# A change to a kernel

A Trainium2 kernel in Tile. Each change is traced through the code before it is run; then its result is given, and at the end why.

## The inputs

From the reference program:

~~~python
D_MODEL = 1024
BATCH = 1
SEQ = 256
DEPTH = 2
GRID_W = 64
CTX_LEN = 256
EPS = 1e-6
HEAD_DIM = 64
N_Q_HEADS = 8
N_KV_HEADS = 2
Q_PER_KV = N_Q_HEADS // N_KV_HEADS
ATTN_WIDTH = N_Q_HEADS * HEAD_DIM
KV_WIDTH = N_KV_HEADS * HEAD_DIM
WINDOW = 128
ATTN_BLOCK = 128
ROPE_THETA = 10000.0
AXIS_DIM = HEAD_DIM // 2
HG_HEADS = 4
HG_K = 64
HG_V = 64
HG_WIDTH = HG_HEADS * HG_V
HG_CHUNK = 64
GM_GROUPS = 4
GM_DIM = 64
GM_WIDTH = GM_GROUPS * GM_DIM
GM_CHUNK = 128
MIX_WIDTH = ATTN_WIDTH + HG_WIDTH + GM_WIDTH
IN_SPLITS = (ATTN_WIDTH, KV_WIDTH, KV_WIDTH, HG_WIDTH, HG_WIDTH, HG_WIDTH, HG_WIDTH, HG_WIDTH, GM_WIDTH, GM_WIDTH)
IN_WIDTH = ATTN_WIDTH + 2 * KV_WIDTH + 5 * HG_WIDTH + 2 * GM_WIDTH
FFN_DIM = 2816
N_EXPERTS = 8
TOP_K = 2
EXPERT_DIM = 3584
N_DENSE = (DEPTH + 1) // 2
N_MOE = DEPTH // 2
kernel_name = 'hybrid_hgrn2_swa_gmlp_moe_dit_block'
_drawn_inputs = setup_inputs
def setup_inputs(seed: int = 0) -> dict:
    key = jax.random.key(seed)
    ks = jax.random.split(key, 24)
    D = D_MODEL
    def nrm(k, shape, s):
        return jax.random.normal(k, shape, jnp.float32) * s
    return {
        'x': nrm(ks[0], (BATCH, SEQ, D), 1.0),
        'c': nrm(ks[1], (BATCH, D), 1.0),
        'ctx': nrm(ks[2], (BATCH, CTX_LEN, D), 1.0),
        'c_ctx': nrm(ks[3], (D,), 1.0),
        'w_ada': nrm(ks[4], (DEPTH, D, 6 * D), 0.5 * D ** -0.5),
        'b_ada': nrm(ks[5], (DEPTH, 6 * D), 0.02),
        'w_in': nrm(ks[6], (DEPTH, D, IN_WIDTH), D ** -0.5),
        'w_out': nrm(ks[7], (DEPTH, MIX_WIDTH, D), MIX_WIDTH ** -0.5),
        'q_norm_gain': 1.0 + nrm(ks[8], (DEPTH, HEAD_DIM), 0.02),
        'k_norm_gain': 1.0 + nrm(ks[9], (DEPTH, HEAD_DIM), 0.02),
        'attn_sink': nrm(ks[10], (DEPTH, N_Q_HEADS), 0.5),
        'hgrn_lower_bound': nrm(ks[11], (2, DEPTH, HG_WIDTH), 1.0),
        'hgrn_out_gain': 1.0 + nrm(ks[12], (DEPTH, HG_V), 0.02),
        'gmlp_w_s': nrm(ks[13], (DEPTH, GM_GROUPS, GM_CHUNK, GM_CHUNK), GM_CHUNK ** -0.5),
        'gmlp_b_s': 1.0 + nrm(ks[14], (DEPTH, GM_GROUPS, GM_CHUNK), 0.02),
        'gmlp_norm_gain': 1.0 + nrm(ks[15], (DEPTH, GM_WIDTH), 0.02),
        'ffn_w_gate': nrm(ks[16], (N_DENSE, D, FFN_DIM), D ** -0.5),
        'ffn_w_up': nrm(ks[17], (N_DENSE, D, FFN_DIM), D ** -0.5),
        'ffn_w_down': nrm(ks[18], (N_DENSE, FFN_DIM, D), FFN_DIM ** -0.5),
        'moe_router': nrm(ks[19], (N_MOE, D, N_EXPERTS), D ** -0.5),
        'moe_w_gate': nrm(ks[20], (N_MOE, N_EXPERTS, D, EXPERT_DIM), D ** -0.5),
        'moe_w_up': nrm(ks[21], (N_MOE, N_EXPERTS, D, EXPERT_DIM), D ** -0.5),
        'moe_w_down': nrm(ks[22], (N_MOE, N_EXPERTS, EXPERT_DIM, D), EXPERT_DIM ** -0.5),
    }
def setup_inputs(seed=0):
    import zlib
    import numpy as np
    out = dict(_drawn_inputs(seed))
    spreads = {}
    factors = {'q_norm_gain': 8.0,
     'k_norm_gain': 8.0,
     'attn_sink': 8.0,
     'hgrn_lower_bound': 3.62,
     'hgrn_out_gain': 8.0,
     'gmlp_b_s': 8.0,
     'gmlp_norm_gain': 8.0}
    for name, (base, spread) in spreads.items():
        noise = np.random.default_rng([zlib.crc32(name.encode()), seed]).standard_normal(out[name].shape)
        drawn = base * np.exp(spread * noise) if base else spread * noise
        out[name] = jnp.asarray(drawn.astype(out[name].dtype))
    for name, factor in factors.items():
        out[name] = (out[name] * factor).astype(out[name].dtype)
    return out
~~~

## The kernel

This version passes the check below. Parts that the changes do not touch are left out, as marked.

~~~python
from collections import deque
import numpy as np
from contextlib import ExitStack
import concourse.bass as bass
import concourse.tile as tile
from concourse import mybir
F32 = mybir.dt.float32
F32R = mybir.dt.float32r
U8 = mybir.dt.uint8
U32 = mybir.dt.uint32
I32 = mybir.dt.int32
AF = mybir.ActivationFunctionType
# ... lines 13 to 16 left out
P = 128
D = 1024
KD = 8
# ... lines 20 to 27 left out
LAT = (0, 1)
CTX = (2, 3)
TTS = (2, 3, 0, 1)
class Mem:
    def __init__(self):
        self.free = {4: deque(), 2: deque(), 1: deque()}
        self.used = {}
    def add(self, pool, kb, n, mark=""):
        self.free[kb].extend(pool.ring(1024 * kb, name=f"m{mark}{kb}_{i}") for i in range(n))
    def get(self, kb, shape, name, dt=F32):
        slot = self.free[kb].popleft()
        n = int(np.prod(shape[1:]))
        t = slot.tile([P, 256 * kb], dt, name=name)[:, :n]
        if len(shape) > 2:
            d = "abcd"[:len(shape) - 1]
            t = t.rearrange(f"p ({' '.join(d)}) -> p {' '.join(d)}", **{x: int(m) for x, m in zip(d, shape[1:])})
        self.used[id(t)] = kb, slot, t
        return t
    def room(self, kb, n):
        for _ in range(1 << 16):
            if len(self.free[kb]) >= n:
                return
            yield
        raise RuntimeError("no slot is ever freed")
    def put(self, *tiles):
        for t in tiles:
            kb, slot, _ = self.used.pop(id(t))
            self.free[kb].append(slot)
class Stream:
    def __init__(self, nc, plan, mem, raw, hl):
        self.nc, self.plan, self.mem = nc, plan, mem
# ... lines 59 to 64 left out
    def grow(self, raw, hl):
        free = self.mem.free[4]
        self.raw_free.extend(free.popleft() for _ in range(raw))
        self.hl_free.extend((free.popleft(), free.popleft()) for _ in range(hl))
    def close(self):
        for _, _, s in self.hl.values():
# ... lines 71 to 74 left out
    def load(self):
        while self.n_dma < len(self.plan) and self.raw_free:
            i = self.n_dma
            ap, w = self.plan[i]
            slot = self.raw_free.popleft()
            r = slot.tile([P, 1024], F32, name=f"raw{i}")
            self.raw[i] = r, slot
            self.nc.sync.dma_start(r[:, :w], ap)
            self.n_dma += 1
    def step(self):
# ... lines 85 to 89 left out
            self.hl[i] = [x.tile([P, 1024], F32R, name=f"{t}{i}") for x, t in zip(s, ("hi", "lo"))] + [s]
        h, l, _ = self.hl[i]
# ... lines 92 to 100 left out
        if self.part == 2 or whole:
# ... lines 102 to 104 left out
            self.raw_free.append(slot)
            self.load()
    def tick(self, n=1):
        for _ in range(n):
            if self.n_split < self.n_dma and (self.part or self.hl_free):
                self.step()
    def need(self, n=1):
        while self.n_done < self.n_out:
            self.hl_free.append(self.hl.pop(self.n_done)[2])
            self.n_done += 1
        while self.n_split < self.n_out + n:
            self.step()
        r = [self.hl[i][:2] for i in range(self.n_out, self.n_out + n)]
        self.n_out += n
        return r[0] if n == 1 else r
class Gen:
# ... lines 121 to 127 stand in the diff
        while gens:
            for g in list(gens):
                try:
                    next(g)
                except StopIteration:
                    gens.remove(g)
    @staticmethod
    def chain(*gens):
        for g in gens:
            yield from g
    @staticmethod
    def weave(*gens, n=8):
        gens = deque(gens)
        live = []
        while gens or live:
            while gens and len(live) < n:
                live.append(gens.popleft())
            for g in list(live):
                if next(g, Gen) is Gen:
# ... lines 147 to 152 stand in the diff
            yield
    def mm3(self, ps, lh, ll, rh, rl, start, stop):
        mm = self.nc.tensor.matmul
        i = mm(ps, lh, rh, start=start, stop=False, skip_group_check=True)
        mm(ps, ll, rh, start=False, stop=False, skip_group_check=True)
        mm(ps, lh, rl, start=False, stop=stop, skip_group_check=True)
        return i
    def small_rstd(self, ssq, inv, tag):
        nc, pl = self.nc, self.sm
        sh = list(ssq.shape)
        a, y, s, o = (pl.tile(sh, F32, tag=t, name=t, bufs=4) for t in ("rsa", "rsy", "rss", tag))
        nc.vector.tensor_scalar(a, ssq, inv, EPS, op0=ALU.mult, op1=ALU.add)
        self.act(y, a, AF.Ln)
        self.act(y, y, AF.Exp, scale=-0.5)
        nc.vector.tensor_tensor(s, y, y, op=ALU.mult)
        nc.vector.scalar_tensor_tensor(s, s, -0.5, a, op0=ALU.mult, op1=ALU.mult)
        nc.vector.scalar_tensor_tensor(o, s, 1.5, y, op0=ALU.add, op1=ALU.mult)
# ... lines 170 to 187 stand in the diff
        def ld(name, shape, src=None):
            t = cp.tile(shape, F32, name=name)
            nc.gpsimd.dma_start(t, A[name] if src is None else src)
            return t
        def bc(name, shape):
            ap = A[name]
            n = int(np.prod(shape[1:]))
            return ld(name, shape, bass.AP(tensor=ap.tensor, offset=ap.offset, ap=[[0, P], [1, n]]))
        self.bcol = ld("bcol", [P, 2, 48])
# ... lines 197 to 214 left out
        self.mods = [cp.tile([P, 48, 2], F32, name=f"mods{l}") for l in range(2)]
# ... lines 216 to 228 left out
        nc, mem = self.nc, self.mem
# ... lines 230 to 258 left out
    def ada_chunk(self, l, n, w=None):
        nc, mem = self.nc, self.mem
# ... lines 261 to 264 left out
        ps = self.psum("u")
# ... lines 266 to 274 left out
        yield from self.mem.room(2, 1)
        sb = mem.get(2, [P, 512], "adas")
        self.act(sb, ps, AF.Copy)
        self.done(ps)
        yield
        yield from self.avail("t")
# ... lines 281 to 285 left out
        m = self.mods[l][:, 4 * n:4 * n + 4, :]
        b = self.bcol[:, l, 4 * n:4 * n + 4]
        nc.vector.reduce_sum(m, p2.rearrange("p (c j r) -> p c r j", c=4, j=4)[:, :, 0:2, :], axis=AX.X)
        self.done(p2)
        nc.vector.tensor_tensor(m, m, b[:, :, None].to_broadcast([P, 4, 2]), op=ALU.add)
# ... lines 291 to 296 stand in the diff
        self.act(s, self.X[k], AF.Square)
        if k == 0:
            self.sq = s
        else:
            nc.vector.tensor_tensor(self.sq, self.sq, s, op=ALU.add)
            mem.put(s)
    def norm_mod(self, l, base):
        nc, mem = self.nc, self.mem
        X, mods, acc = self.X, self.mods[l], self.sq
        ps = self.psum("u")
        nc.tensor.matmul(ps, self.ones, acc, start=True, stop=True)
        a, y = mem.get(2, [P, T], "na"), mem.get(2, [P, T], "ny")
        nc.vector.tensor_scalar(a, ps, 1.0 / D, EPS, op0=ALU.mult, op1=ALU.add)
        self.done(ps)
        self.act(y, a, AF.Ln)
        self.act(y, y, AF.Exp, scale=-0.5)
        self.act(acc, y, AF.Square)
        nc.vector.scalar_tensor_tensor(a, a, -0.5, acc, op0=ALU.mult, op1=ALU.mult)
        nc.vector.scalar_tensor_tensor(y, a, 1.5, y, op0=ALU.add, op1=ALU.mult)
# ... lines 316 to 318 left out
        for k in range(KD):
            h = mem.get(4, [P, 2, T], f"hx{k}", F32R)
            self.hx.append(h)
            t = mem.get(2, [P, T], "nt")
            sl = [slice(256 * z, 256 * z + 256) for z in range(2)]
            sc = [mods[:, base + 8 + k, z:z + 1] for z in range(2)]
            sh = [mods[:, base + k, z:z + 1] for z in range(2)]
            if k % 2 == 0:
                for z, s in enumerate(sl):
                    nc.vector.scalar_tensor_tensor(t[:, s], X[k][:, s], sc[z], y[:, s], op0=ALU.mult, op1=ALU.mult)
                    self.act(h[:, 0, s], t[:, s], AF.Identity, bias=sh[z])
                for z, s in enumerate(sl):
                    nc.vector.scalar_tensor_tensor(h[:, 1, s], t[:, s], sh[z], h[:, 0, s].bitcast(F32),
                                                   op0=ALU.add, op1=ALU.subtract)
            else:
                nc.gpsimd.tensor_tensor(t, X[k], y, op=ALU.mult)
                for z, s in enumerate(sl):
                    self.act(t[:, s], t[:, s], AF.Identity, scale=sc[z], bias=sh[z])
                self.act(h[:, 0], t, AF.Copy)
                nc.vector.tensor_tensor(h[:, 1], t, h[:, 0].bitcast(F32), op=ALU.subtract)
# ... lines 339 to 345 stand in the diff
            tts = TTS if l == 0 or name in self.ALL1 else LAT
            ps, bank, first = {}, {}, None
            for tt in tts[::2]:
# ... lines 349 to 351 left out
            for kh in range(2):
                wh, wl = self.ws.need()
                wh, wl = (x.rearrange("p (k n) -> p k n", k=4) for x in (wh, wl))
                for tt in tts:
                    ts = slice(tt * P, tt * P + P)
                    for k in range(4):
# ... lines 358 to 360 left out
                                     kh == 1 and k == 3)
                        if new:
                            if tt % 2:
# ... lines 364 to 369 stand in the diff
                    self.ws.tick()
                    yield name
    def opened(self, name, l):
        st, mem = self.st, self.mem
        nq = 4 if l == 0 else 2
        if name == "gu":
            st["uv"] = [mem.get(4, [P, 2, 512], "uv") for _ in range(nq // 2)]
        elif name == "hff":
            st["k2"] = [mem.get(4, [P, 2, 512], "hk") for _ in range(2)]
# ... lines 379 to 382 left out
        elif name == "hi":
            st["v4"] = mem.get(4, [P, 4, 256], "hv")
        elif name == "hq":
            st["q4"] = mem.get(4, [P, 4, 256], "hq")
        elif name == "hg":
            st["gg"] = mem.get(4, [P, 4, 256], "hgg")
        elif name == "akv":
            st["kv"] = mem.get(4, [P, 4, 256], "akv")
        elif name == "aq0":
            st["aq"] = [mem.get(4, [P, 2, 512], "aq") for _ in range(nq // 2)]
    def uv(self, tt, h):
        return self.st["uv"][tt // 2][:, tt % 2, 256 * h:256 * h + 256]
    def aq(self, tt):
        return self.st["aq"][tt // 2][:, tt % 2]
    def silu(self, ps, o, c):
        nc = self.nc
        e = self.mem.get(1, [P, 256], "ge")
        self.act(e, ps, AF.Exp, scale=-1.0)
        nc.vector.tensor_scalar(e, e, BIG, None, op0=ALU.min)
        self.act(e, e, AF.Ln, bias=self.one)
        self.act(e, e, AF.Exp, scale=-1.0)
# ... lines 404 to 414 stand in the diff
        s = slice(256 * d, 256 * d + 256)
        e, g = mem.get(1, [P, 256], "ge"), mem.get(1, [P, 256], "gg")
        k = st["k", tt][:, s]
        self.act(e, ps, AF.Exp, scale=-1.0)
        nc.vector.tensor_scalar(e, e, BIG, None, op0=ALU.min)
        self.act(g, e, AF.Ln, bias=self.one)
        self.act(k, g, AF.Exp, scale=-1.0)
        nc.vector.tensor_tensor(k, k, e, op=ALU.mult)
        if l == 1:
            nc.vector.tensor_tensor(k, k, self.nlb[:, d], op=ALU.mult)
            nc.vector.tensor_tensor(e, e, self.lb1[:, d], op=ALU.mult)
            self.act(e, e, AF.Ln, bias=self.one)
            nc.vector.tensor_tensor(g, g, e, op=ALU.subtract)
        self.act(st["gh", tt][:, s], g, AF.Copy)
        nc.vector.tensor_tensor(st["gl", tt][:, s], g, st["gh", tt][:, s].bitcast(F32), op=ALU.subtract)
        mem.put(e, g)
    def evac_hi(self, l, tt, ps, name):
        v = self.st["v", tt] = self.st["v4"][:, tt]
        self.act(v, ps, AF.Copy)
# ... lines 434 to 436 left out
    def evac_hg(self, l, tt, ps, name):
        g = self.st["g", tt] = self.st["gg"][:, tt]
        self.silu(ps, g, 1.0)
        gv = g.rearrange("p (h d) -> p h d", h=4)
# ... lines 441 to 447 left out
        nc, st, mem = self.nc, self.st, self.mem
        gh, gl, k, v = (st[x, tt] for x in ("gh", "gl", "k", "v"))
        yield from self.avail("u")
        ps = self.psum("u")
# ... lines 452 to 458 left out
        self.act(kd, ps, AF.Exp, scale=-1.0)
# ... lines 460 to 477 left out
    def hgrn_step(self, d, tt, el):
        nc, st = self.nc, self.st
        kv = st["KV", tt][:, 2 * d:2 * d + 2]
        S = self.mem.get(1, [P, 2, P], f"S{d}")
        nc.gpsimd.memset(S, 0.0)
        prev = st.get(("S", d))
# ... lines 484 to 493 left out
    def hgrn_ctx_states(self):
        nc, st = self.nc, self.st
        E = {}
        for tt in CTX:
# ... lines 498 to 504 left out
            e = self.sm.tile([P, 4, 2], F32, tag="elc", name="elc", bufs=2)
            self.act(e, ps[:, :8].rearrange("p (a b) -> p a b", b=2), AF.Exp, scale=-1.0)
            self.done(ps)
# ... lines 508 to 515 left out
        for tt in CTX:
            self.mem.put(st["KV", tt])
    def hgrn_transposes(self, tt):
        nc, st = self.nc, self.st
        for kind in ("kf", "kb", "q"):
            yield from self.avail("t")
            ps = self.psum("t")
            src = st["q", tt] if kind == "q" else st["k", tt]
# ... lines 524 to 529 stand in the diff
            yield
    def hgrn_expo(self, tt, lv):
        nc, st = self.nc, self.st
        E = []
        for d in range(2):
            yield from self.avail("u")
# ... lines 536 to 542 left out
            yield from self.mem.room(2, 1)
            e = self.mem.get(2, [P, 2, 2, P], f"E{d}")
            self.act(e.rearrange("p l h t -> p h l t"), ps.rearrange("p (h l t) -> p h l t", h=2, l=2),
                     AF.Exp, scale=-1.0)
            self.done(ps)
            E.append(e)
        return E
    def hgrn_cum(self, tt, E):
        nc, st = self.nc, self.st
# ... lines 552 to 557 left out
    def hgrn_scores(self, tt):
        nc, st, mem = self.nc, self.st, self.mem
        yield from self.mem.room(2, 1)
        ST = st["ST", tt] = mem.get(2, [P, 2, 2, P], "ST")
        yield from self.mem.room(1, 1)
        ks = mem.get(1, [P, 256], "ks")
        dg = self.sm.tile([P, 4], F32, tag="dg", name="dg", bufs=2)
        nc.vector.tensor_tensor(ks, st["k", tt][:, :256], st["k", tt][:, 256:], op=ALU.add)
# ... lines 566 to 575 left out
        yield
        for n, lv in enumerate(order):
            if n < 3:
# ... lines 579 to 584 stand in the diff
                def v(x):
                    return x.rearrange("p (b c m) -> p b c m", c=2, m=m)
                e = [v(E[lv][d][:, j].rearrange("p h t -> p (h t)")) for d in range(2)]
                yield from self.mem.room(1, 2)
# ... lines 589 to 595 left out
                yield from self.avail("u", 2)
                pp = [self.psum("u") for _ in range(2)]
# ... lines 598 to 615 left out
    def hgrn_out(self, l, tt, Sin):
        nc, st, mem = self.nc, self.st, self.mem
# ... lines 618 to 635 left out
        ss = self.sm.tile([P, 4], F32, tag="hss", name="hss", bufs=2)
# ... lines 637 to 639 left out
        nc.vector.reduce_sum(ss, sq, axis=AX.X)
        rs = self.small_rstd(ss, 1.0 / 64, "hrs")
# ... lines 642 to 654 left out
    def hgrn(self, l):
        st, mem = self.st, self.mem
        st["Ss"] = []
        def states(tts, last):
            Sin = {}
            for d in range(2):
                for j, tt in enumerate(tts if d == 0 else tts[::-1]):
                    Sin[d, tt] = st.get(("S", d))
                    if j == 0 or not last:
                        self.hgrn_step(d, tt, st["el", d, tt])
            return Sin
        def outs(tts, Sin):
            return self.weave(*[self.hgrn_out(l, tt, [Sin[0, tt], Sin[1, tt]]) for tt in tts])
        if l == 0:
            yield from self.weave(self.hgrn_tile(2), self.hgrn_tile(3))
            mem.put(st["k2"][1])
            Sin = states(CTX, False)
            yield
            yield from self.weave(self.hgrn_tile(0), self.hgrn_tile(1), outs(CTX, Sin))
        else:
            yield from self.weave(self.hgrn_ctx_states(), self.hgrn_tile(0), self.hgrn_tile(1))
        mem.put(st["k2"][0])
        Sin = states(LAT, True)
        yield
        yield from outs(LAT, Sin)
        mem.put(st["v4"], st["q4"], st["gg"], *st["Ss"])
# ... lines 681 to 689 left out
    def attn_tables(self, l):
# ... lines 691 to 694 left out
        for ti in range(2):
            for z, g in enumerate((self.qgs, self.kg[:, l])):
# ... lines 697 to 699 left out
                gv = g.rearrange("p (a b c) -> p a b c", a=2, b=2)
                for b in range(2):
                    nc.vector.tensor_tensor(o[:, :, b], r[:, :, b], gv[:, :, 1 - b], op=ALU.mult)
    def attn_keys(self, l):
        nc, st, mem = self.nc, self.st, self.mem
        KT = st["KT"] = [mem.get(4, [P, 2, T], "KT", F32R) for _ in range(2)]
        ss = self.sm.tile([P, 4, 2], F32, tag="kss", name="kss")
        for tt in TTS:
            k = st["kv"][:, tt, :128].rearrange("p (h d) -> p h d", h=2)
            kk = mem.get(1, [P, 2, 64], "kk")
            nc.vector.tensor_tensor(kk, k, k, op=ALU.mult)
            nc.vector.reduce_sum(ss[:, tt, :], kk, axis=AX.X)
            mem.put(kk)
        rs = self.small_rstd(ss, 1.0 / 64, "krs")
        yield
        for tt in TTS:
            k = st["kv"][:, tt, :128].rearrange("p (h d) -> p h d", h=2)
            yield from self.mem.room(1, 1)
            kt = mem.get(1, [P, 2, 2, 64], "kk")
            kk, k2 = kt[:, 0], kt[:, 1]
            if tt in LAT:
                nc.vector.tensor_tensor(kk, k, self.rt[:, tt, 2][:, None, :].to_broadcast([P, 2, 64]), op=ALU.mult)
                self.swap_mul(k2, k, self.rt[:, tt, 3], 2)
                nc.vector.tensor_tensor(kk, kk, k2, op=ALU.add)
            else:
                nc.vector.tensor_tensor(kk, k, self.kg[:, l][:, None, :].to_broadcast([P, 2, 64]), op=ALU.mult)
            nc.vector.tensor_tensor(kk, kk, rs[:, tt, :, None].to_broadcast([P, 2, 64]), op=ALU.mult)
            yield from self.mem.room(2, 1)
            kd = mem.get(2, [P, 2, 2, 2, 64], "kdup", F32R)
            self.act(kd[:, 0], kk[:, :, None, :].to_broadcast([P, 2, 2, 64]), AF.Copy)
            nc.vector.tensor_tensor(kd[:, 1, :, 0], kk, kd[:, 0, :, 0].bitcast(F32), op=ALU.subtract)
            nc.vector.tensor_copy(kd[:, 1, :, 1], kd[:, 1, :, 0].bitcast(F32))
            yield
            yield from self.avail("t")
            ps = self.psum("t")
            for j in range(4):
                nc.tensor.transpose(ps[:, j * P:j * P + P],
                                    kd[:, j // 2, j % 2].rearrange("p a b -> p (a b)").bitcast(F32), self.ident)
            for z in range(2):
                self.act(KT[z][:, :, tt * P:tt * P + P], ps[:, 256 * z:256 * z + 256].rearrange("p (a b) -> p a b", a=2),
                         AF.Copy)
# ... lines 741 to 765 stand in the diff
            nc.vector.tensor_tensor(t1, q, self.rt[:, tt, 0][:, None, :].to_broadcast([P, 4, 64]), op=ALU.mult)
            self.swap_mul(t2, q, self.rt[:, tt, 1], 4)
            nc.vector.tensor_tensor(t1, t1, t2, op=ALU.add)
        else:
            nc.vector.tensor_tensor(t1, q, self.qgs[:, None, :].to_broadcast([P, 4, 64]), op=ALU.mult)
        nc.vector.tensor_tensor(t1, t1, rs, op=ALU.mult)
        yield from mem.room(4, 3)
        qt = mem.get(4, [P, 2, 512], "qt", F32R)
        qd, QT = qt[:, 0].rearrange("p (h z d) -> p h z d", h=4, z=2), qt[:, 1].rearrange("p (h t) -> p h t", h=4)
        self.act(qd[:, :, 0], t1, AF.Copy)
# ... lines 776 to 778 left out
        yield from self.avail("t")
        ps = self.psum("t")
        for j in range(4):
            nc.tensor.transpose(ps[:, j * P:j * P + P], qd[:, j].rearrange("p a b -> p (a b)").bitcast(F32), self.ident)
        self.act(QT, ps.rearrange("p (a b) -> p a b", a=4), AF.Copy)
        self.done(ps)
# ... lines 785 to 789 left out
        sm, nm, es = (self.sm.tile([P, 4], F32, tag=n, name=n, bufs=4) for n in ("asum", "anm", "aes"))
# ... lines 791 to 824 left out
        nc.vector.tensor_tensor(es, nm, self.sink[:, l, 4 * g:4 * g + 4], op=ALU.add)
        self.act(es, es, AF.Exp)
        nc.vector.tensor_tensor(es, es, sm, op=ALU.add)
        nc.vector.reciprocal(es, es)
        yield from self.mem.room(1, 1)
        o = mem.get(1, [P, 4, 64], "ao")
        nc.vector.tensor_tensor(o, po[:, :256].rearrange("p (h d) -> p h d", h=4),
                                es[:, :, None].to_broadcast([P, 4, 64]), op=ALU.mult)
        self.done(po)
        yield
        yield from self.avail("t")
# ... lines 836 to 841 left out
        yield
    def gmlp(self, l, tts):
        nc, st, mem = self.nc, self.st, self.mem
# ... lines 845 to 856 stand in the diff
            mem.put(sq)
            yield
        rs = self.small_rstd(ss[:, t0:t0 + n], 1.0 / 64, "grs")
        yield
        for tt in tts:
            g4 = self.uv(tt, 1).rearrange("p (g c) -> p g c", g=4)
            nc.vector.tensor_tensor(g4, g4, rs[:, tt - t0, :, None].to_broadcast([P, 4, 64]), op=ALU.mult)
            nc.vector.tensor_tensor(self.uv(tt, 1), self.uv(tt, 1), gm, op=ALU.mult)
            yield
            yield from self.avail("u")
            ps = self.psum("u")
            for g in range(4):
                cs = slice(64 * g, 64 * g + 64)
                nc.tensor.matmul(ps[:, cs], wt[:, g], self.uv(tt, 1)[:, cs], start=True, stop=True, skip_group_check=True)
            nc.vector.tensor_tensor(g4, ps[:, :256].rearrange("p (g c) -> p g c", g=4),
                                    self.bsT[:, l, :, None].to_broadcast([P, 4, 64]), op=ALU.add)
            self.done(ps)
            nc.vector.tensor_tensor(self.uv(tt, 0), self.uv(tt, 0), self.uv(tt, 1), op=ALU.mult)
            yield
            yield from self.avail("t")
            pt = self.psum("t")
            for j in range(2):
                nc.tensor.transpose(pt[:, j * P:j * P + P], self.uv(tt, 0)[:, j * P:j * P + P], self.ident)
            self.to_mix(6, tt, pt)
            yield
        mem.put(wt, gm, *st["uv"])
    def mixer(self, l, filler):
        mem = self.mem
        self.st = {}
        tts = TTS if l == 0 else LAT
        if l == 0:
            self.mix = self.mixt = [mem.get(4, [P, 2, T], "mix") for _ in range(4)]
        else:
            self.mixt = [mem.get(4, [P, 4, 256], "mix") for _ in range(2)]
            self.mix = [self.mixt[i // 2][:, 2 * (i % 2):2 * (i % 2) + 2] for i in range(4)]
# ... lines 892 to 924 stand in the diff
        self.st["done"] = True
    KORD = (6, 7, 4, 5, 0, 1, 2, 3)
    def split_mix(self, l, ks):
        nc, mem = self.nc, self.mem
        for k in ks:
            if l == 0:
                t = mem.get(4, [P, 2, T], f"mx{k}", F32R)
                self.mxt.append(t)
            elif k % 2 == 0:
                t2 = mem.get(4, [P, 2, 2, 256], f"mx{k}", F32R)
                self.mxt.append(t2)
            m = self.mx[k] = t if l == 0 else t2[:, k % 2]
            s = self.mix[k // 2][:, k % 2]
            self.act(m[:, 0], s, AF.Copy)
            nc.vector.tensor_tensor(m[:, 1], s, m[:, 0].bitcast(F32), op=ALU.subtract)
    def out_proj0(self):
        for d in range(8):
# ... lines 942 to 944 left out
            for j, k in enumerate(self.KORD):
# ... lines 946 to 950 left out
    def residual(self, col, d, ps, square=True):
# ... lines 952 to 959 left out
    def ffn(self):
        nc, mem, hx = self.nc, self.mem, self.hx
# ... lines 962 to 1042 left out
        nc, mem = self.nc, self.mem
        ps = self.psum("u")
# ... lines 1045 to 1054 left out
    def router_scaled(self):
        nc = self.nc
        self.rsc = self.sm.tile([P, KD, 8], F32, tag="rsc", name="rsc", bufs=1)
        nc.vector.tensor_tensor(self.rsc, self.router, self.mods[1][:, 32:40, 0:1].to_broadcast([P, KD, 8]), op=ALU.mult)
        ps = self.psum("t")
        for k in range(KD):
            self.mm(ps, ps[:, :8], self.mods[1][:, 24 + k, 0:1].to_broadcast([P, P]), self.router[:, k], k == 0, k == 7)
        self.shr = self.sm.tile([P, 8], F32, tag="shr", name="shr", bufs=1)
        nc.vector.tensor_copy(self.shr, ps[:, :8])
        self.done(ps)
    def moe_prep(self, ga, sh, sc):
        nc, sm, mem, xt = self.nc, self.sm, self.mem, self.xt
# ... lines 1067 to 1069 left out
        ss, lg = t_("mss", [P, 2]), t_("lg", [P, 2, 8])
# ... lines 1071 to 1075 left out
        rs = []
# ... lines 1077 to 1081 left out
        for tt in LAT:
# ... lines 1083 to 1118 left out
        chain = nc.vector.tensor_copy(rk, pr[:, :24].rearrange("p (a b) -> p a b", a=3))
# ... lines 1120 to 1130 left out
        for tt in LAT:
# ... lines 1132 to 1141 left out
        nc, mem = self.nc, self.mem
        oh = mem.get(4, [P, 2, ne, P], "oh", F32R)
        for tt in LAT:
# ... lines 1145 to 1183 left out
        nc, mem = self.nc, self.mem
        (xh, xl), ohT, gs, done = xg
        py = [self.psum("mm") for i in range(2)]
# ... lines 1187 to 1234 left out
        for tt in LAT:
# ... lines 1236 to 1250 left out
    def moe_rest_expert(self, one):
        nc, A, mem = self.nc, self.A, self.mem
        cols = [self.sm.tile([P, 2, 8], F32, tag=f"col{i}", name=f"col{i}", bufs=1) for i in range(3)]
# ... lines 1254 to 1284 left out
    def plan(self):
        A = self.A
# ... lines 1287 to 1310 left out
    def done(self, *banks):
        for b in banks:
            self.banks[self.kind[id(b)]].append(b)
    def avail(self, kind, n=1):
        for _ in range(1 << 16):
            if len(self.banks[kind]) >= n:
                return
            yield
        raise RuntimeError("no bank is ever freed")
    def mm(self, bank, out, lhsT, rhs, start, stop):
        i = self.nc.tensor.matmul(out, lhsT, rhs, start=start, stop=stop, skip_group_check=True)
        if start and id(bank) in self.last:
            self.after(i, self.last[id(bank)])
        self.last[id(bank)] = i
    def ada(self, chunks):
        for l, n in chunks:
            yield from self.ada_chunk(l, n)
    def build(self):
        nc, tc, A = self.nc, self.tc, self.A
        with ExitStack() as ctx:
            cp = ctx.enter_context(tc.tile_pool(name="const", bufs=1))
            self.sm = ctx.enter_context(tc.tile_pool(name="small", bufs=2))
# ... lines 1333 to 1337 left out
            ps = ctx.enter_context(tc.tile_pool(name="ps", bufs=1, space=PSUM))
# ... lines 1339 to 1344 left out
            self.sil = cp.tile([P, KD, 32], F32, name="sil")
# ... lines 1346 to 1349 left out
            self.ws.load()
            w += [self.ada_load(0, n) for n in (1, 3)]
            nc.gpsimd.memset(self.sil, 0.0)
            self.act(self.sil[:, :, 0:2], cT, AF.Silu)
            self.load_consts(cp)
            self.lnexp()
# ... lines 1356 to 1359 left out
            for i, n in enumerate((0, 2, 1, 3)):
                self.run(self.ada_chunk(0, n, w[i]))
                if i == 1:
                    for _ in range(4):
                        next(nm)
            self.run(nm)
            mem.put(*self.Xt)
            self.load_masks()
            def filler0():
# ... lines 1369 to 1377 stand in the diff
            if self.dbg: self.dbg_mix("mix0")
            if self.stop == "mix0": return c1.close()
# ... lines 1380 to 1401 stand in the diff
                self.split_mix(1, self.KORD[:4])
                yield
                yield from self.out_early(rows["ga"])
# ... lines 1405 to 1409 left out
            mem.free[2].clear()
            mem.free[1].clear()
            c1.close()
            more = ctx.enter_context(tc.tile_pool(name="more", bufs=1, side="right"))
            mem.add(more, 4, N4B, "x")
            self.ws.grow(RAW2 - RAW1, SP2 - SP1)
            self.ws.load()
# ... lines 1417 to 1428 left out
    def moe_layer(self):
        nc, tc, mem = self.nc, self.tc, self.mem
# ... lines 1431 to 1434 left out
        for e in range(0, NE, 2):
            bg = self.moe_gather(e + 2, 2, 0, xg, *srg) if e + 2 < NE else iter(())
            for i, _ in enumerate(self.chain(self.moe_expert(xg[e], self.ws.need),
# ... lines 1438 to 1441 left out
            for _ in bg:
                pass
# ... lines 1444 to 1449 left out
        for tt in LAT:
            for z in range(2):
                s = slice(512 * z, 512 * z + 512)
                self.nc.sync.dma_start(self.out[tt * P:tt * P + P, s], self.xt[tt][:, s])
# ... lines 1454 to 1461 stand in the diff
    Mf = np.zeros((P, 8, P), np.float32)
    Mb = np.zeros((P, 8, P), np.float32)
    mask = np.zeros((P, 7, P), np.float32)
    for lv in range(7):
# ... lines 1466 to 1468 left out
        Mf[:, lv] = np.where(right, (r >= mid) & (r <= j), (r > j) & (r < mid))
        Mb[:, lv] = np.where(right, (r >= mid) & (r < j), (r >= j) & (r < mid))
# ... lines 1471 to 1473 left out
    rev = np.stack([r > j, r < j], 1).astype(np.float32)
    band = np.zeros((P, 2, P), np.float32)
    band[:, 0] = np.where(j <= r, 0.0, NEG)
    band[:, 1] = np.where(j >= r, 0.0, NEG)
    pos = np.arange(256)
    inv = (10000.0 ** (-np.arange(0, 32, 2, dtype=np.float32) / 32)).astype(np.float32)
    ar = (pos // 64).astype(np.float32)[:, None] * inv
    ac = (pos % 64).astype(np.float32)[:, None] * inv
    cos = np.concatenate([np.cos(ar), np.cos(ar), np.cos(ac), np.cos(ac)], 1)
    sin = np.concatenate([-np.sin(ar), np.sin(ar), -np.sin(ac), np.sin(ac)], 1)
    rope = np.stack([cos, sin], 1).reshape(2, P, 2, 64).transpose(1, 0, 2, 3)
    f = lambda a: np.ascontiguousarray(a, dtype=np.float32)
    return dict(Mf=f(Mf), Mb=f(Mb), lmask=f(mask), rev=f(rev), band=f(band),
                rope=f(rope), ident=np.eye(P, dtype=np.float32),
                iota=f(np.broadcast_to(np.arange(256), (P, 256))),
                tri=f(r < j))
def _layout(inp):
    g = {k: np.asarray(v) for k, v in inp.items()}
    c = np.ascontiguousarray
    d = _consts()
    xc = np.concatenate([g["x"][0], g["ctx"][0]], 0)
    d["xT"] = c(xc.T.reshape(KD, P, T).transpose(1, 0, 2))
# ... lines 1496 to 1505 stand in the diff
    d["w_out0"] = c(w[0].reshape(KD, P, KD, P).transpose(2, 1, 0, 3))
    d["w_out1"] = c(w[1].reshape(KD, P, 2, 512)[list(Gen.KORD)].reshape(4, 2, P, 2, 512).transpose(3, 0, 2, 1, 4))
    gu = np.stack([g["ffn_w_gate"][0], g["ffn_w_up"][0]], 0)
    d["ffn_gu"] = c(gu.reshape(2, KD, P, 22, P).transpose(3, 0, 2, 1, 4))
    d["ffn_d"] = c(g["ffn_w_down"][0].reshape(2, 11, P, 8, P).transpose(0, 3, 2, 1, 4))
    for n, s in (("moe_g", "moe_w_gate"), ("moe_u", "moe_w_up")):
        d[n] = c(g[s][0].reshape(NE, 4, 2, P, 7, 512).transpose(0, 4, 1, 3, 2, 5))
    d["moe_d"] = c(g["moe_w_down"][0].reshape(NE, 28, P, D))
    d["router"] = c(g["moe_router"][0].reshape(KD, P, NE).transpose(1, 0, 2))
# ... lines 1515 to 1519 left out
def kernel(**inputs):
# ... lines 1521 to 1524 left out
    A = {}
    for n, a in arrays.items():
        A[n] = nc.dram_tensor("in_" + n, a.shape, mybir.dt.from_np(a.dtype), kind="ExternalInput").ap()
# ... lines 1528 to 1532 left out
~~~

## The check

Each version is built for the chip and then run in the instruction-level simulator with its race detector on. The run must end, and the outputs must be finite and agree with the reference within bounds. A version can fail by a data race, a semaphore race, a deadlock, NaN or inf, wrong values, a read of memory that it has not written, or a refusal by the build. The simulator fills memory that was never written with NaN and refuses most reads of bytes that still belong to an earlier tile. Tile gives a tile its slot at its first write; tiles of one tag take their slots in the order in which the code first writes them, while other ready work may be reordered; a deadlock over slots is found when the kernel is built.

## Change 1, to the kernel above

~~~diff
--- before.py
+++ after.py
@@ -121,7 +121,7 @@
     def __init__(self, tc, A, out):
         self.tc, self.nc, self.A, self.out = tc, tc.nc, A, out
         self.dbg = self.stop = self.table = None
-        self.gelus = []
+        self.others, self.exps = [], []
     @staticmethod
     def run(*gens):
         gens = [g for g in gens if g is not None]
@@ -147,6 +147,11 @@
                     live.remove(g)
                 else:
                     yield
+    @staticmethod
+    def slowly(g, n):
+        for _ in g:
+            for _ in range(n + 1):
+                yield
     def ticking(self, g, n=1):
         for _ in g:
             self.ws.tick(n)
@@ -170,18 +175,21 @@
         return o
     def act(self, out, in_, func, **kw):
         i = self.nc.scalar.activation(out, in_, func, **kw)
-        if func in (AF.Exp, AF.Ln) and self.table is not None:
+        if func in (AF.Exp, AF.Ln):
             self.after(i, self.table)
-        elif func == AF.Gelu:
-            self.gelus.append(i)
+            self.exps.append(i)
+        elif func in (AF.Gelu, AF.Silu):
+            for e in self.exps:
+                self.after(i, e)
+            self.others.append(i)
         return i
     def after(self, a, b):
         self.tc.add_manual_dep(a.ins, b.ins.name, NOSYNC, reason="order")
     def lnexp(self):
         t = self.nc.scalar.preload_act_table_set(LNEXP)
-        for g in self.gelus:
+        for g in self.others:
             self.after(t, g)
-        self.gelus = []
+        self.others, self.exps = [], []
         self.table = t
     def load_consts(self, cp):
         nc, A = self.nc, self.A
@@ -291,6 +299,42 @@
         if 2 <= n < 4 or 8 <= n < 10:
             nc.vector.tensor_scalar(m, m, 1.0, None, op0=ALU.add)
         yield
+    def ada_columns(self):
+        nc, mem, A = self.nc, self.mem, self.A
+        sil = []
+        for z in range(2):
+            yield from mem.room(4, 3)
+            t = mem.get(4, [P, D], "silb")
+            nc.gpsimd.dma_start(t, bass.AP(tensor=A["crow"].tensor, offset=A["crow"].offset + D * z, ap=[[0, P], [1, D]]))
+            self.act(t, t, AF.Silu)
+            sil.append(t)
+        yield from mem.room(4, 2)
+        junk = mem.get(4, [P, D], "junk")
+        todo = [(0, i) for i in range(40, 48)] + [(1, i) for i in range(48)]
+        w = {}
+        def load(i):
+            w[i] = mem.get(4, [P, D], "adat")
+            nc.sync.dma_start(w[i], A["w_adaT"][todo[i][0], todo[i][1]])
+        for i, (l, c) in enumerate(todo):
+            if i not in w:
+                yield from mem.room(4, 1)
+                load(i)
+            if i + 1 < len(todo) and mem.free[4]:
+                load(i + 1)
+            yield
+            zs = 2 if l == 0 or c < 16 else 1
+            for z in range(zs):
+                nc.vector.scalar_tensor_tensor(junk, w[i], 1.0, sil[z], op0=ALU.mult, op1=ALU.mult,
+                                               accum_out=self.mods[l][:, c, z:z + 1])
+            mem.put(w.pop(i))
+            if c % 8 == 7:
+                m = self.mods[l][:, c - 7:c + 1, :zs]
+                b = self.bcol[:, l, c - 7:c + 1]
+                nc.vector.tensor_tensor(m, m, b[:, :, None].to_broadcast([P, 8, zs]), op=ALU.add)
+                if c in (15, 39):
+                    nc.vector.tensor_scalar(m, m, 1.0, None, op0=ALU.add)
+            yield
+        mem.put(junk, *sil)
     def square(self, k):
         nc, mem = self.nc, self.mem
         s = mem.get(2, [P, T], "nsq")
@@ -339,7 +383,7 @@
             mem.put(t)
             yield
         mem.put(y)
-    COLS = ("gu", "gv", "hff", "hfb", "hq", "hi", "hg", "akv", "aq0", "aq1")
+    COLS = ("hff", "hfb", "hq", "hi", "hg", "akv", "aq0", "aq1", "gu", "gv")
     ALL1 = ("hff", "hfb", "hi", "akv")
     def proj(self, l):
         for name in self.COLS:
@@ -364,6 +408,8 @@
                                 self.after(i, first)
                             first = i
                     if kh == 1:
+                        while len(self.mem.free[1]) < 2:
+                            yield name
                         getattr(self, "evac_" + name[:2])(l, tt, ps[tt], name)
                         if tt in bank:
                             self.done(bank[tt])
@@ -404,11 +450,9 @@
         nc.vector.scalar_tensor_tensor(o, ps, c, e, op0=ALU.mult, op1=ALU.mult)
         self.mem.put(e)
     def evac_gu(self, l, tt, ps, name):
-        self.act(self.uv(tt, 0), ps, AF.Gelu)
+        self.act(self.uv(tt, 0), ps, AF.Copy)
     def evac_gv(self, l, tt, ps, name):
-        self.act(self.uv(tt, 1), ps, AF.Gelu)
-        if tt == 1:
-            self.lnexp()
+        self.act(self.uv(tt, 1), ps, AF.Copy)
     def evac_hf(self, l, tt, ps, name):
         nc, st, mem = self.nc, self.st, self.mem
         d = name == "hfb"
@@ -524,6 +568,7 @@
             o = 256 if kind == "kb" else 0
             for hp in range(2):
                 nc.tensor.transpose(ps[:, hp * P:hp * P + P], src[:, o + hp * P:o + hp * P + P], self.ident)
+            yield from self.mem.room(1, 1)
             t = st[kind + "T", tt] = self.mem.get(1, [P, 256], "T" + kind)
             self.act(t, ps[:, :256], AF.Copy)
             self.done(ps)
@@ -579,6 +624,7 @@
                 E[order[n + 1]] = yield from self.hgrn_expo(tt, order[n + 1])
                 yield
             if lv == 6:
+                yield from mem.room(1, 2)
                 self.hgrn_cum(tt, E[6])
             for j in range(2 if lv < 6 else 1):
                 m = 64 >> (lv + j)
@@ -741,25 +787,25 @@
             self.done(ps)
             mem.put(kt, kd)
             yield
-    def attn_qstats(self, tts):
+    def attn_qstats(self, tts, g):
         nc, st = self.nc, self.st
-        ss = self.sm.tile([P, 4, 8], F32, tag="qss", name="qss")
+        ss = self.sm.tile([P, 4, 4], F32, tag="qss", name="qss")
         for tt in tts:
-            yield from self.mem.room(2, 1)
-            t = self.mem.get(2, [P, 8, 64], "aqs")
-            self.act(t, self.aq(tt).rearrange("p (h d) -> p h d", h=8), AF.Square)
+            yield from self.mem.room(1, 1)
+            t = self.mem.get(1, [P, 4, 64], "aqs")
+            self.act(t, self.aq(tt)[:, 256 * g:256 * g + 256].rearrange("p (h d) -> p h d", h=4), AF.Square)
             nc.vector.reduce_sum(ss[:, tt], t, axis=AX.X)
             self.mem.put(t)
             yield
         t0, n = min(tts), len(tts)
-        rs = self.small_rstd(ss[:, t0:t0 + n], 1.0 / 64, "qrs")
+        rs = self.small_rstd(ss[:, t0:t0 + n], 1.0 / 64, f"qrs{g}")
         for i in range(n):
-            st["qrs", t0 + i] = rs[:, i]
+            st["qrs", t0 + i, g] = rs[:, i]
         yield
     def attn_tile(self, l, tt, g):
         nc, st, mem = self.nc, self.st, self.mem
         q = self.aq(tt)[:, 256 * g:256 * g + 256].rearrange("p (h d) -> p h d", h=4)
-        rs = st["qrs", tt][:, 4 * g:4 * g + 4, None].to_broadcast([P, 4, 64])
+        rs = st["qrs", tt, g][:, :, None].to_broadcast([P, 4, 64])
         yield from self.mem.room(1, 2)
         t1, t2 = mem.get(1, [P, 4, 64], "aq1"), mem.get(1, [P, 4, 64], "aq2")
         if tt in LAT:
@@ -845,12 +891,17 @@
         yield from self.mem.room(2, 1)
         wt = mem.get(2, [P, 4, P], "wsT")
         nc.gpsimd.dma_start(wt, self.A["wsT"][l])
+        yield from mem.room(1, 1)
         gm = mem.get(1, [P, 256], "gmg")
         ap = self.A["gmlp_norm_gain"]
         nc.gpsimd.dma_start(gm, bass.AP(tensor=ap.tensor, offset=ap.offset + 256 * l, ap=[[0, P], [1, 256]]))
         t0, n = min(tts), len(tts)
+        for uv in st["uv"]:
+            self.act(uv, uv, AF.Gelu)
+        self.lnexp()
         ss = self.sm.tile([P, 4, 4], F32, tag="gss", name="gss")
         for tt in tts:
+            yield from mem.room(1, 1)
             sq = mem.get(1, [P, 256], "gsq")
             self.act(sq, self.uv(tt, 1), AF.Square)
             nc.vector.reduce_sum(ss[:, tt], sq.rearrange("p (g c) -> p g c", g=4), axis=AX.X)
@@ -892,33 +943,33 @@
         self.mx, self.mxt = {}, []
         self.attn_tables(l)
         gm, hg = self.gmlp(l, tts), self.hgrn(l)
+        at0 = self.chain(self.attn_keys(l), self.attn_qstats(tts, 0),
+                         self.weave(*[self.attn_tile(l, tt, 0) for tt in tts], n=3))
+        at1 = self.chain(self.attn_qstats(tts, 1), self.weave(*[self.attn_tile(l, tt, 1) for tt in tts], n=3))
         sides = []
         prev = None
-        def advance(n):
-            for s, r in list(sides):
-                for _ in range(n * r):
+        starts = dict(hi=(hg, 2), aq0=(at0, 1))
+        def advance():
+            for s, n in list(sides):
+                for _ in range(n):
                     if next(s, self) is self:
-                        sides.remove((s, r))
+                        sides.remove((s, n))
                         break
         for name in self.proj(l):
             if name != prev:
-                if prev == "gv":
-                    sides.append((gm, 1))
+                if prev in starts:
+                    sides.append(starts[prev])
                 if prev == "hfb" and l == 1:
                     mem.put(self.lbt)
-                if prev == "hq":
-                    for _ in gm:
-                        pass
-                    sides = []
-                if prev == "hi":
-                    sides.append((hg, 2))
                 prev = name
-            advance(1)
+            advance()
         mem.put(*self.hx)
-        at = self.chain(self.attn_keys(l), self.attn_qstats(tts),
-                        self.weave(*[self.attn_tile(l, tt, g) for g in range(2) for tt in tts], n=3))
-        self.st["late"] = self.chain(*[s for s, _ in sides])
-        self.run(self.flagged(self.st["late"]), at, filler)
+        rest = [s for s, _ in sides]
+        if rest[0] is hg:
+            rest[0] = self.flagged(hg)
+        else:
+            self.st["done"] = True
+        self.run(*rest[:-1], self.chain(gm), self.chain(rest[-1], at1), filler)
         mem.put(self.st["kv"], *self.st["aq"], *self.st["KT"], self.rt)
     def flagged(self, g):
         yield from g
@@ -1369,9 +1420,8 @@
                 yield from self.ada([(0, n) for n in range(4, 8)])
                 yield from mem.room(4, 10)
                 self.load_X()
-                yield from self.ada([(0, n) for n in range(8, 12)])
+                yield from self.ada([(0, n) for n in range(8, 10)])
                 self.lower_bound()
-                yield from self.ada([(1, n) for n in range(0, 4)])
             self.mixer(0, self.ticking(filler0()))
             self.split_mix(0, self.KORD)
             mem.put(*self.mixt)
@@ -1380,22 +1430,20 @@
             self.run(self.out_proj0())
             if self.dbg: self.dbg_x("x1")
             self.run(self.norm_mod(0, 24))
-            self.run(self.ffn())
+            self.run(self.ffn(), self.slowly(self.ada_columns(), 1))
             if self.dbg: self.dbg_x("x2")
             if self.stop == "ffn0": return c1.close()
             self.lnexp()
             self.run(self.norm_mod(1, 0))
             self.tokens()
+            self.router_scaled()
             rows = {}
             def filler1():
-                yield from self.ada([(1, n) for n in range(4, 12)])
                 for c, n in ((16, "ga"), (24, "sh"), (32, "sc"), (40, "gf")):
                     yield from mem.room(4, 4)
                     yield from self.avail("t", 2)
                     rows[n] = self.rows_of(c, n)
                     yield
-                yield from self.avail("t")
-                self.router_scaled()
                 while "done" not in self.st:
                     yield
                 yield from mem.room(4, 8)
@@ -1454,8 +1502,8 @@
 RAW1, SP1 = 3, 2
 RAW2, SP2 = 16, 5
 PRE = 2
-N4, N2, N1 = 31, 12, 34
-N4B = 14
+N4, N2, N1 = 34, 12, 22
+N4B = 11
 def _consts():
     t = np.arange(P)
     r, j = t[:, None], t[None, :]
@@ -1496,10 +1544,12 @@
     cc = np.stack([g["c"][0], g["c_ctx"]], 1)
     d["cT"] = c(cc.reshape(KD, P, 2).transpose(1, 0, 2))
     d["w_ada"] = c(g["w_ada"].reshape(2, 4, 2, P, 12, 512).transpose(0, 4, 1, 3, 2, 5))
+    d["w_adaT"] = c(g["w_ada"].reshape(2, D, 48, P).transpose(0, 2, 3, 1))
+    d["crow"] = c(np.stack([g["c"][0], g["c_ctx"]], 0))
     d["bcol"] = c(g["b_ada"].reshape(2, 48, P).transpose(2, 0, 1))
     o = dict(aq=(0, 512), ak=(512, 640), av=(640, 768), hq=(768, 1024), hff=(1024, 1280), hfb=(1280, 1536),
              hi=(1536, 1792), hg=(1792, 2048), gu=(2048, 2304), gv=(2304, 2560))
-    cols = np.concatenate([np.arange(*o[n]) for n in ("gu", "gv", "hff", "hfb", "hq", "hi", "hg", "ak", "av", "aq")])
+    cols = np.concatenate([np.arange(*o[n]) for n in ("hff", "hfb", "hq", "hi", "hg", "ak", "av", "aq", "gu", "gv")])
     w = g["w_in"][:, :, cols]
     d["w_in"] = c(w.reshape(2, 2, 4, P, 10, 256).transpose(0, 4, 1, 3, 2, 5))
     w = g["w_out"]
~~~

### Trace

1. The diff, hunk by hunk.
 - `__init__`: `gelus` becomes `others` and `exps`. A new `slowly` repeats yields.
 - `act`, `lnexp`: Gelu and Silu are ordered after earlier Exp/Ln, and the next table load after them.
 - `ada_columns`: new; 4 KiB slots for `silb` (2), `junk`, `adat`; writes `mods`.
 - `COLS`: `gu`, `gv` move last. `proj`: a wait for two 1 KiB slots before each evacuation.
 - `evac_gu`, `evac_gv`: Copy. The Gelu moves into `gmlp`.
 - `hgrn_transposes`, `hgrn_scores`: extra `room` waits.
 - `attn_qstats`, `attn_tile`: per head group, tags `qrs0`/`qrs1`, `qss` [P,4,4].
 - `gmlp`: `room` waits, Gelu over whole `uv` tiles, `lnexp`.
 - `mixer`: `hg` starts after `hi`, `at0` after `aq0`; `gm` and `at1` run after the projections.
 - `build`: chunks (0,10), (0,11) and all of layer 1 go to `ada_columns`; `router_scaled` moves ahead of mixer 1.
 - N4 31→34, N1 34→22, N4B 14→11.
 - `_layout`: `w_adaT`, `crow`, new column order.

2. Can an Exp meet `self.table` = None, now that the guard is gone? Before `self.lnexp()` the printed activation is `self.act(self.sil[:, :, 0:2], cT, AF.Silu)`, which takes the other branch with an empty `exps`. `norm_mod` and its Ln come later. `load_consts` is partly left out; nothing printed there uses Exp. Closed on the printed lines.

3. Do the new order edges form a cycle? Each edge runs from a newly emitted instruction to an older one: Gelu to earlier exps, table load to `others`, later Exp to `self.table`. All point backwards in program order, so there is no cycle. A table load in `gmlp` waits for its Gelus, which wait for every Exp since the previous load. The Trainium skill (ScalarE: Activation LUTs) says a function missing from the active set gives wrong values without a fault. These edges keep Exp out of the Gelu window.

4. `ada_columns` data. `w_ada` [2,1024,6144] is reshaped to (2,D,48,P) and transposed to [2,48,P,D], so `A["w_adaT"][l, c]` is [128,1024], 4 KiB per partition: one slot. Element (p,d) is w[d,128c+p]. `crow` row z is broadcast with step 0 over 128 partitions, offset `D * z`. The product summed over d lands in `mods[l][:, c, z:z+1]`, the same p/c layout as `bcol` (`reshape(2, 48, P).transpose(2, 0, 1)`). All operands are F32 in SBUF on VectorE: two tensor inputs, an immediate, and a [P,1] accumulator, all from partition 0. Legal on the printed text.

5. Bias and +1. At c=47 of layer 0 the slice is 40:48; for layer 1, at c=7,15,...,47. The +1 applies for c in (15,39), i.e. columns 8–15 and 32–39. The old code used chunks 2,3 (8–15) and 8,9 (32–39). Equal. Layer 0 columns 32–39 still come from `ada_chunk`, n=8,9.

6. Who reads layer 1 column 1 for c ≥ 16, now unwritten? `norm_mod(1, 0)` reads base 0..15 with both z, and `zs` is 2 there. `router_scaled` reads `32:40, 0:1` and `24 + k, 0:1`. The layer-1 residuals act on latents only. `rows_of` is left out. No printed reader of the missing bytes.

7. Layer 0 columns 40–47 are needed by the FFN gate while `ada_columns` runs beside `ffn`. Are they written first in code order? `slowly(g, 1)` advances g in rounds 1, 3, 5, ... Column i is computed in advance 2i+2, so column 47 and the bias come at advance 16, round 31, if no `room` wait intervenes. All 56 columns need about 112 advances, about 224 rounds. `ffn` is left out, so its yields before the first `residual` cannot be counted. Open, but nothing printed shows a miss.

8. Slots in `ada_columns`: two `silb`, one `junk` and one or two `adat`. Each waits in `room` or checks `mem.free[4]`. N4 rises by three, as many as the long-held tiles. `ffn`'s own gets are left out. `mem.put(junk, *sil)` returns all.

9. Space: old 31·4+12·2+34 = 182 KiB; new 34·4+24+22 = 182 KiB. Later, N4+N4B is 45 in both. The small tags barely change. Space closes.

10. `w_in`: `cols` is hff, hfb, hq, hi, hg, ak, av, aq, gu, gv; `COLS` is hff, hfb, hq, hi, hg, akv, aq0, aq1, gu, gv. In 256-column blocks these match.

11. `mixer` starts. `proj` yields at least once per (kh, tt): at least eight per name in layer 0. At the first yield of name `hg`, `hi`, `hq` and `hfb` have been evacuated, as `hg` needs. At the first yield of `aq1`, `aq0` and `akv` are done, as `attn_keys` and `attn_qstats(tts, 0)` need: group 0 reads only columns 0–255. `at1` follows after `aq1`. `st["qrs", tt, g]` is set before `attn_tile`, with shape [P,4] broadcast to [P,4,64]. Closed.

12. Python slot exhaustion: `opened` and `attn_keys` take 4 KiB slots with no wait. Now `KT` (2) can be live with `hx` (8), `mix` (4), the stream (RAW1+2·SP1 = 7), `k2` (2), `v4`, `q4`, `gg`, `kv` (4), `aq` (2) and `uv` (2): 31 of 34, plus the `gh`/`gl` holders in left-out lines. Those may be partly released by `hg`. Tight; the deciding lines are left out.

13. 1 KiB slots: could `while len(self.mem.free[1]) < 2: yield name` spin for ever? Each yield calls `advance()`, so `hg` and `at0` move and free slots. New `room` waits guard the transposes, scores and `gmlp`. `hgrn_step` and the first `attn_keys` loop still take a slot unguarded, but the shortage at 22 cannot be derived.

14. Layer 1: `filler1` waits for `done`, then `split_mix(1, self.KORD[:4])` reads k = 6,7,4,5. Rows 6,7 are written by `gm` through `to_mix(6, ...)`. Formerly `gm` was drained at `hq`; now `done` follows only `hg`. Can `hg` finish before `gm`? During the projections `hg` gets 2 advances on each of 4+8+4+4+4+4 = 28 yields, 56 in all, then one per round. `gm` needs two yields for squares, one after rstd, and three per tile: about 9 rounds plus bank waits.

15. `hg` in layer 1 weaves three generators, each with an extra yield per round. Each tile has three transpose yields, then level yields and bank waits, followed by the output weave. That plausibly exceeds 56 advances by more than ten. `filler1` also spends at least four rounds on rows and waits for eight free slots. `gm` should finish first, though no line enforces it. A narrow hazard remains.

16. `rest`: if `hg` remains it is wrapped in `flagged`; if `at0` ended early, `rest[-1]` is the flagged `hg` and `at1` follows it. Both orders work unless both had ended, which step 15 makes unlikely.

17. `gmlp`: Copy into `uv` halves, then Gelu over each whole tile. Layer 0 has two tiles with all four tt written; layer 1 has one with tt 0,1. No unwritten byte is read.

18. Weighing: no certain fault on the printed lines. The riskiest accesses are `split_mix` of rows 6,7 (unwritten data if `hg` ended first) and the gate columns 40–47 read in `ffn`. The first is held by the short length of `gm` against the remainder of `hg`, the second by the early place of those columns in `todo`. Space and slot totals balance. The forecast is a pass, with moderate doubt.

Verdict before the run: it passes the check (chance of passing: 66 in 100).

### Result

The version read memory that it had not written, or went out of bounds.

~~~text
RuntimeError: Attempt to read data for sbuf tensor mix_6658 (id: 952) accessed memory that's potentially conflicting with
  - adat_6525 (line 40, 
~~~

## Trying a fix

Step 14 holds the fault. The cut message names `mix_6658`, likely layer 1's second `mix` tile, over `adat_6525`, an older tile: `split_mix` likely reads rows 6,7 before `gm` writes them. `done` must count both `hg` and `gm`, which keeps the new projection order.

~~~diff
--- before.py
+++ after.py
@@ -969,10 +969,10 @@
             rest[0] = self.flagged(hg)
         else:
-            self.st["done"] = True
-        self.run(*rest[:-1], self.chain(gm), self.chain(rest[-1], at1), filler)
+            self.st["done"] = 1
+        self.run(*rest[:-1], self.flagged(gm), self.chain(rest[-1], at1), filler)
         mem.put(self.st["kv"], *self.st["aq"], *self.st["KT"], self.rt)
     def flagged(self, g):
         yield from g
-        self.st["done"] = True
+        self.st["done"] = self.st.get("done", 0) + 1
     KORD = (6, 7, 4, 5, 0, 1, 2, 3)
     def split_mix(self, l, ks):
@@ -1445,5 +1445,5 @@
                     rows[n] = self.rows_of(c, n)
                     yield
-                while "done" not in self.st:
+                while self.st.get("done", 0) < 2:
                     yield
                 yield from mem.room(4, 8)
~~~

`split_mix` now comes in code order after every `to_mix` of `hg` and `gm`, whichever ends first, so its four rows are written. The filler holds no bank while it waits, and `gm` takes no 4 KiB slot, so the wait should end; the `uv` slot is then free. No space total changes. A wrong value or another early read that this fault hid remains possible, but a pass is more likely. Chance of passing: 82 in 100.

The patched version passed the check.

The run confirms that counting both ends before `split_mix` is enough for this check; the patched version was not run on a chip. The patch cures the fault: it only holds back `split_mix`, and `out_early` behind it, in code order until `gm` has also ended. The `else` hunk was not tested alone. "The filler holds no bank while it waits" rests partly on `rows_of`, which is left out.

## Why change 1 failed

The rule, from the check: most reads of bytes that still belong to an earlier tile are refused, those of `split_mix` among them, so every `to_mix` must be emitted before the `split_mix` of its rows. Before the change, `for _ in gm: pass` at `prev == "hq"` drained `gm` first, and `"done"` then had only `hg` to cover. By the code, a chip would be harmed: stale weights would enter the output projection. Not run.

The trace in hindsight. Steps 14 and 15 found the missing wait, then reduced it to "a narrow hazard" on a guess about which generator ends first, "though no line enforces it". Step 16 went wrong outright: "Both orders work unless both had ended". With `hg` ended and `at0` alive, the `else` sets `"done"` before `gm` has run one instruction. Without room or bank waits, `filler1` then yields four times and reads on its fifth advance, while `gm` emits its first `to_mix` on its sixth. Which branch ran is not printed.

Step 14's "56 in all" is only a minimum: the new `while len(self.mem.free[1]) < 2: yield name` can add yields, and each gives `hg` two more advances. Step 15's "extra yield per round" is not in `weave`, which yields once for each live generator that has not ended. In the printed code, the `yield` after `self.ws.tick(n)` belongs to `ticking`, so the estimate of the length of `hg` was too high on that count.

In step 16's both-ended case `rest[0]` would fail on an empty list; the patched version keeps that indexing, and its run did not trip it. Step 7's open question on columns 40–47 also stands unchanged there, and that run did not trip it either.

To carry over. When a producer that was drained at a fixed point becomes a generator run beside its consumer, check that the consumer's wait covers that producer's writes of the bytes that the consumer reads. A flag that only another generator sets, or an estimate of which ends first, does not order those writes before the read.
